# A change to a kernel

A Trainium2 kernel in raw Bass. Each change is traced through the code before it is run; then its result is given, and at the end why.

## The inputs

From the reference program:

~~~python
D_MODEL = 1024
BATCH = 1
SEQ = 1024
DEPTH = 2
DEC_BATCH = 8
DEC_SEQ = 1
PAST_LEN = 2048
PAGE_SIZE = 128
N_A = (DEPTH + 1) // 2
N_B = DEPTH - N_A
A_HEADS = 4
A_INNER = D_MODEL
A_HDIM = A_INNER // A_HEADS
CONV_W = 4
A_CHUNK = 128
B_GROUPS = ((128, 1), (512, 4), (2048, 16))
N_GROUPS = len(B_GROUPS)
B_HEADS = 4
B_HDIM = D_MODEL // 8
B_WIDTH = B_HEADS * B_HDIM
B_BLOCK = 128
N_MEM = 256
M_HEADS = 4
M_HDIM = D_MODEL // 8
M_WIDTH = M_HEADS * M_HDIM
ROPE_THETA = 10000.0
EPS = 1e-6
A_IN = 3 * A_INNER + 2 * M_WIDTH
B_IN = N_GROUPS * B_WIDTH + B_WIDTH + 2 * M_WIDTH
KV_B = N_GROUPS * 2 * B_WIDTH
kernel_name = 'yoco_mlstm_dilated_attn_step'
~~~

The reference program's inputs, by name, type and shape:

~~~text
x_prompt: float32 [1, 1024, 1024]
x_sample: float32 [8, 1, 1024]
mem_prompt: float32 [1, 256, 1024]
state_conv: float32 [1, 8, 3, 1024]
state_C: float32 [1, 8, 4, 256, 256]
state_n: float32 [1, 8, 4, 256]
state_m: float32 [1, 8, 4]
cache_win0: float32 [8, 128, 2, 4, 128]
cache_win1: float32 [8, 512, 2, 4, 128]
cache_win2: float32 [8, 2048, 2, 4, 128]
cache_mem_kv: float32 [2, 8, 256, 2, 4, 128]
g_pre: float32 [2, 1024]
g_post: float32 [2, 1024]
w_in_a: float32 [1, 1024, 4096]
conv_w_a: float32 [1, 4, 1024]
conv_b_a: float32 [1, 1024]
w_q_a: float32 [1, 4, 256, 256]
w_k_a: float32 [1, 4, 256, 256]
w_v_a: float32 [1, 4, 256, 256]
w_if_a: float32 [1, 3072, 8]
b_if_a: float32 [1, 8]
g_hn_a: float32 [1, 1024]
skip_a: float32 [1, 1024]
w_out_a: float32 [1, 1536, 1024]
g_kv: float32 [1024]
w_kv_b: float32 [1024, 3072]
w_in_b: float32 [1, 1024, 3072]
w_out_b: float32 [1, 1024, 1024]
w_mkv: float32 [2, 1024, 1024]
~~~

## The kernel

This version passes the check below. Parts that the changes do not touch are left out, as marked.

~~~python
import itertools
from contextlib import ExitStack
import concourse.bass as bass
from concourse import mybir
F32 = mybir.dt.float32
BF16 = mybir.dt.bfloat16
ALU = mybir.AluOpType
ACT = mybir.ActivationFunctionType
AX = mybir.AxisListType
P = 128
T = 1024
NS = 8
# ... lines 13 to 17 left out
HP = H * NS
# ... lines 19 to 25 left out
ROW_STATE, ROW_CW, ROW_CB, ROW_GPRE, ROW_GPOST, ROW_GHN, ROW_SKIP, ROW_GKV, NROW = 0, 24, 28, 29, 31, 33, 34, 35, 36
# ... lines 27 to 31 left out
        self.sem, self.n = sem, 0
# ... lines 33 to 35 left out
def build(nc, a, o):
    with ExitStack() as ctx:
# ... lines 38 to 40 left out
        def sig(name):
            if name not in signals:
                signals[name] = Signal(ctx.enter_context(nc.semaphore(name)))
            return signals[name]
# ... lines 45 to 54 left out
        XTRA = sb("XTRA", [P, NCH * 3 * CH])
# ... lines 56 to 59 left out
        SM = sb("SM", [P, 660])
# ... lines 61 to 68 left out
        qs_d = dram("sample_query", [5, HP, P])
# ... lines 70 to 100 left out
        SHARE = SM[:, 552:648].rearrange("p (c g h) -> p c g h", c=8, g=3)
# ... lines 102 to 141 left out
        PAIRS = []
        for x, first in (("Azg0", 2 * D), ("Ao1", D + 2 * P), ("Azg1", 2 * D + 2 * P), ("Ao2", D + 4 * P),
                         ("Azg2", 2 * D + 4 * P), ("Ao3", D + 6 * P), ("Aqm01", 3 * D), ("Aqm23", 3 * D + 2 * P),
                         ("Azg3", 2 * D + 6 * P), ("Azm01", 3 * D + 4 * P), ("Azm23", 3 * D + 6 * P)):
            PAIRS.append((x, w_in_a, first, None))
        PA = len(PAIRS)
        for g in range(3):
            for x, w, first, row in (("v", w_kv, 2 * g + 1, ROW_GKV), ("k", w_kv, 2 * g, ROW_GKV), ("q", w_in_b, g, ROW_STATE)):
                for h in (0, 2):
                    PAIRS.append((f"{x}{g}", w, (first * H + h) * P, row))
        for x, first in (("zg", 3), ("qm", 4), ("zm", 5)):
            for h in (0, 2):
                PAIRS.append((x, w_in_b, (first * H + h) * P, ROW_GPRE + 1))
# ... lines 155 to 576 left out
        def stage2_sp(sp):
# ... lines 578 to 581 left out
            for c in range(NCH):
                if c >= 3:
                    sp.wait_ge(sig("ct_done").sem, H * (c - 2))
                sp.dma_start(BS[:, c % 3].rearrange("p h x t -> p (h x t)"),
                             rr_d[c].rearrange("h x t -> (h x t)").partition_broadcast(P))\
                    .then_inc(sig(f"rows{c % 3}_broadcast").sem, 16)
# ... lines 588 to 605 left out
        def stage2_pool(pool):
            for c in range(NCH):
                pool.wait_ge(sig(f"rows{c % 3}_broadcast").sem, 16 * (c // 3 + 1))
# ... lines 609 to 724 left out
        def stage2_dve(dve):
# ... lines 726 to 730 left out
            for n in range(NU + 1):
                if n < NU:
                    c, h, b = n // H, n % H, n % 2
                    if h == 0:
                        dve.wait_ge(sig(f"rows{c % 3}_broadcast").sem, 16 * (c // 3 + 1))
# ... lines 736 to 818 left out
        def gates_sp(sp):
# ... lines 820 to 828 left out
            for h in range(H):
                rows = slice(64 + h * NS, 64 + (h + 1) * NS)
                sp.dma_start(XTRA[rows, 768:1024], a["state_n"][0, :, h, :]).then_inc(sig("pair_inputs").sem, 16)
                sp.dma_start(XTRA[rows, 1792:1793], a["state_m"][0, :, h:h + 1],
                             allow_slow_non_contiguous=True).then_inc(sig("pair_inputs").sem, 16)
        def pair_scalars_dve(dve, part):
            def col(i, n=1):
                return SC32[:, i:i + n]
            def do(ins):
                ins.then_inc(step.up(), 1)
# ... lines 839 to 868 left out
        def pair_scalars_sp(sp):
# ... lines 870 to 874 left out
            for h in range(H):
                rows = slice(64 + h * NS, 64 + (h + 1) * NS)
                sp.dma_start(o["n_s"][0, :, h, :], XTRA[rows, 1536:1792]).then_inc(sig("states_saved").sem, 16)
                sp.dma_start(o["m_s"][0, :, h:h + 1], XTRA[rows, 1796:1797],
# ... lines 879 to 882 left out
        def pairs_stored(i):
            return sig(f"rows{state_buffer(i)}_out").sem, 16 * state_uses(i)
        def pair_load(sp, i):
# ... lines 886 to 889 left out
            elif i >= 3:
# ... lines 891 to 939 left out
        ZG = (4, 5), (14, 15), (4, 5), (4, 5)
# ... lines 941 to 947 left out
        def gated(u):
            return PAIRS[u // 2][0][1] in "oz"
        def gate_applied(kind, n):
            u = 2 * [x[0] for x in PAIRS].index(kind) + n
            return sig("tables_applied").sem, sum(1 for k in range(u + 1) if gated(k))
        TABLES_A = sum(1 for k in range(2 * PA) if gated(k))
# ... lines 954 to 1020 left out
        AVERAGED = PS[:, 3:6, 0:SEG]
# ... lines 1022 to 1057 left out
        def first_copy_act(act, u):
            kind = PAIRS[u // 2][0]
# ... lines 1060 to 1088 left out
        def gate_act(act, u):
            complete(act, u)
            z = tiles2(dest(u), ranges(u)[0], ranges(u)[2])
            nc.scalar.activation(z, z, ACT.Sigmoid if PAIRS[u // 2][0][1] == "o" else ACT.Silu)\
                .then_inc(sig("tables_applied").up(), 1)
# ... lines 1094 to 1145 left out
        def head_dve(dve, x, h):
# ... lines 1147 to 1161 left out
            if n in (10, 11):
                e = n - 10
                dve.wait_ge(job_done.sem, done(f"mean{h}"))
                ins = nc.vector.tensor_tensor(seg3(big(6 * h + e)), seg3(big(6 * h + e)), AVERAGED, ALU.subtract)
                if e == 1:
                    ins.then_inc(job_read["dve"].up(), 1)
# ... lines 1168 to 1176 left out
            if n in (22, 24):
# ... lines 1178 to 1181 left out
                ins = nc.vector.scalar_tensor_tensor(out=y, in0=xc(h, e), scalar=vec(ROW_SKIP, j), in1=y,
                                                     op0=ALU.mult, op1=ALU.add)
                if e == 1:
                    ins.then_inc(sig("y_ready").up(), 1)
            n = x - GATED_3 if h == 3 else n - 25
            if n in (0, 2):
# ... lines 1188 to 1190 left out
                ins = nc.vector.tensor_tensor(big(6 * h + n), big(6 * h + n), big(ZG[h][n]), ALU.mult)
                if n == 1:
                    ins.then_inc(sig("y_ready").up(), 1)
# ... lines 1194 to 1285 left out
        def sample_load(sp, name, n):
# ... lines 1287 to 1294 left out
            elif not whole_group(name, n):
# ... lines 1296 to 1301 left out
            if name == "D" and n % NS == 0:
                sp.wait_ge(sig("query_rows_saved_d").sem, 16 * (n // NS + 1))
# ... lines 1304 to 1361 left out
        def samples_probs_dve(dve, name):
# ... lines 1363 to 1369 left out
            ins = nc.vector.tensor_scalar(row, row, cols[:, 2:3], None, ALU.mult)
            if c["new"]:
                ins.then_inc(step.up(), 1)
                dve.wait_ge(step.sem, step.n)
                ins = nc.vector.tensor_tensor(m["diag"][0:HP, :].rearrange("p (t n) -> p t n", t=nt),
                                              ident[0:HP, 0:HP].unsqueeze(1).to_broadcast([HP, nt, HP]),
                                              row[:, nt * P:nr].unsqueeze(2).to_broadcast([HP, nt, HP]), ALU.mult)
            ins.then_inc(sig("sample_probs").up(), 1)
# ... lines 1378 to 1472 left out
        MEM_A, MEM_B = -1, 3
# ... lines 1474 to 1488 left out
        MEM = {MEM_A: Memory(XTRA[:, 0:2048], XTRA[:, 2048:3072], 2, 3, 6),
               MEM_B: Memory(TRIG[:, 0:2048], WK[:, 7168:8192], 16, 4, 1)}
        def memory_samples(name, l, base, order, tiles, queries, prods, q_row, free, bank=None, misc=TRIG[:, 0:1024]):
            kv = a["cache_mem_kv"][l].rearrange("b (t p) x h d -> b t p x (h d)", p=P)
            samples(name, 2, base, key=lambda b, t: kv[b, t, :, 0, :], value=lambda b, t: kv[b, t, :, 1, :],
                    query=lambda b, t: qs_d[q_row].rearrange("(h b) d -> b h d", b=NS)[b],
# ... lines 1495 to 1510 left out
        def load_memory_kv(sp, l, g):
            sp.dma_start(MEM[g].kv, o["memkv_p"][l, 0].rearrange("(t p) x h d -> p t (x h d)", p=P))\
# ... lines 1513 to 1519 left out
        def memory_keys_pe(pe, g):
            pe.wait_ge(sig("memory_loaded").sem, 16 if g == MEM_A else 32)
            for h in range(H):
                for t in range(2):
                    at = (h % 2) * NMEM + t * P
                    last = nc.tensor.transpose(PS[:, 3 + h // 2, at:at + P], MEM[g].kv[:, t, h * P:(h + 1) * P], ident)
            last.then_inc(sig("memory_keys_turned").up(), 1)
        def memory_keys_act(act, g):
            n = 1 if g == MEM_A else 2
            act.wait_ge(sig("memory_keys_turned").sem, n)
            nc.scalar.activation(MEM[g].keys.rearrange("p (b n) -> p b n", b=2), PS[:, 3:5, :],
                                 ACT.Copy, scale=SCALE).then_inc(sig("memory_keys_ready").up(), 1)
        def memory_query_cols_act(act, g):
            nc.scalar.activation(HSS.rearrange("p (h b) -> p h b", h=H),
                                 cols4(MEM[g].q0, MEM[g].stride, T, W), ACT.Copy).then_inc(sig("query_cols").up(), 1)
# ... lines 1535 to 1537 left out
        def memory_query_act(act, l):
            n = (1, 5)[l]
            act.wait_ge(sig("query_rows_turned").sem, n)
            nc.scalar.activation(ROWS_M[l], PS[0:HP, 5, 0:P], ACT.Copy).then_inc(sig("query_rows_read").up(), 1)
            act.wait_ge(sig("query_rows_read").sem, n)
            act.dma_start(qs_d[l], ROWS_M[l]).then_inc(sig("query_rows_saved").sem, 16)
        def quarter(q):
            return q * 2 * P, (q + 1) * 2 * P
        def memory_silu_act(act, g):
            m = MEM[g]
            for q in range(4):
                lo, hi = quarter(q)
                z = cols4(m.z0, m.stride, lo, hi if q < 3 else W)
                nc.scalar.activation(z, z, ACT.Silu).then_inc(sig("tables_applied").up(), 1)
        def memory_gate_dve(dve, g):
            m = MEM[g]
            for q in range(4):
                if g == MEM_A:
                    for kind in ("Azm01", "Azm23"):
                        dve.wait_ge(*gate_applied(kind, q // 2))
                else:
                    dve.wait_ge(sig("tables_applied").sem, TABLES_A + 5 + q + 1)
                dve.wait_ge(*count("out_read", unit(g, 16)))
                y = cols4(m.q0, m.stride, *quarter(q))
                nc.vector.tensor_tensor(y, y, cols4(m.z0, m.stride, *quarter(q)), ALU.mult).then_inc(sig("ym_ready").up(), 1)
        def step_pe(pe, g, s):
            u = unit(g, s)
            if s < 16:
                i, pair = s // 2, s % 2
                nk = nk_of(g, i)
                if s >= 2:
                    pe.wait_ge(*count("probs_ready", u - 1))
                elif g not in MEM:
                    pe.wait_ge(sig("rotated").sem, 8 * g + 6 + 2 * s)
                    pe.wait_ge(sig("rows_copied").sem, 8 * g + 8)
                    if g == 0:
                        pe.wait_ge(sig("masks_cast").sem, 1)
                else:
                    pe.wait_ge(sig("memory_keys_ready").sem, 1 if g == MEM_A else 2)
                bank = PS[:, 3 + u % 2, :]
                if g not in MEM:
                    nc.tensor.matmul(bank[:, 0:2 * nk], BFC[:, M_ID:M_ID + P], mask_of(g, i),
                                     start=True, stop=False, skip_group_check=True)
                for x in range(2):
                    h = 2 * pair + x
                    q = big(MEM[g].q(h) if g in MEM else q_tile(h), i * P, (i + 1) * P)
                    k = MEM[g].keys[:, h * NMEM:(h + 1) * NMEM] if g in MEM else \
                        big(k_tile(h), (i + 1) * P - nk, (i + 1) * P)
                    last = nc.tensor.matmul(bank[:, x * nk:(x + 1) * nk], q, k, start=(g in MEM), stop=True,
                                            skip_group_check=True)
                last.then_inc(sig("scores_ready").up(), 1)
                yield
            if 1 <= s <= 16:
                w, nk = u - 1, nk_of(g, (s - 1) // 2)
# ... lines 1592 to 1598 stand in the diff
                last.then_inc(sig("probs_turned").up(), 1)
                yield
            if s >= 2:
                w, i, pair = u - 2, (s - 2) // 2, s % 2
                nk = nk_of(g, i)
                n = nk // P
                pe.wait_ge(*count("turned_copied", w + 1))
                if s >= 4:
                    pe.wait_ge(*count("out_read", w - 1))
# ... lines 1608 to 1613 stand in the diff
                        p = PROB_T[:, w % 2, x * nk + t * P:x * nk + (t + 1) * P]
                        out = PS[:, 6 + w % 2, x * P:(x + 1) * P]
                        if g in MEM:
                            v = MEM[g].kv[:, t, 512 + h * P:512 + (h + 1) * P]
                            last = nc.tensor.matmul(out, v, p, start=(t == 0), stop=(t == n - 1))
                        else:
                            v = VN[:, i + 1 - n + t, h * P:(h + 1) * P]
                            last = nc.tensor.matmul(out, p, v, start=(t == 0), stop=(t == n - 1))
                last.then_inc(sig("out_ready").up(), 1)
                yield
        def step_act(act, g, s):
            u = unit(g, s)
            if s < 16:
                nk = nk_of(g, s // 2)
                act.wait_ge(*count("max_ready", u + 1))
                if s >= 2:
                    act.wait_ge(*count("probs_turned", u - 1))
                elif g == MEM_A and s == 0:
                    act.wait_ge(sig("y_ready").sem, 2 * H - 1)
                elif g not in MEM and s == 0:
                    for kn in last_two(g):
                        act.wait_ge(*kn_stored(g, kn))
                negmax, total = stat_of(g, s)
                for x in range(2):
                    last = nc.scalar.activation(PROB[:, u % 2, x * nk:(x + 1) * nk],
                                                PS[:, 3 + u % 2, x * nk:(x + 1) * nk], ACT.Exp,
                                                bias=negmax[:, x:x + 1], accum_out=total[:, x:x + 1])
                last.then_inc(sig("probs_ready").up(), 1)
            if 1 <= s <= 16:
                w, nk = u - 1, nk_of(g, (s - 1) // 2)
                act.wait_ge(*count("probs_turned", w + 1))
                if s >= 3:
                    act.wait_ge(*count("out_ready", w - 1))
                nc.scalar.activation(PROB_T[:, w % 2, 0:2 * nk], PS[:, 5, 0:2 * nk],
                                     ACT.Copy).then_inc(sig("turned_copied").up(), 1)
        def step_dve(dve, g, s):
# ... lines 1650 to 1656 left out
            if g in MEM and s < 16:
# ... lines 1658 to 1665 left out
            if s >= 2:
# ... lines 1667 to 1669 left out
                if g in MEM:
                    m = MEM[g]
                    dst = tiles4(m.q0, m.stride)[:, 2 * pair:2 * pair + 2, i * P:(i + 1) * P]
                    ins = nc.vector.tensor_copy(dst, ps.rearrange("p (h n) -> p h n", h=2))
                else:
# ... lines 1675 to 1678 left out
                    ins = nc.vector.tensor_copy(OUTR[:, i % 2, 2 * P * pair:2 * P * (pair + 1)], ps)
                ins.then_inc(sig("out_read").up(), 1)
# ... lines 1681 to 1688 left out
        BLOCKS = (0, 1, 2, 6, 7, 8, 3, 4, 5)
# ... lines 1690 to 1728 left out
        def rows_saved(x, i):
            n = sum(halves_of(y, j) for y in "AB" for j in range(NB) if j % 2 == i % 2 and nth(y, j) <= nth(x, i))
            return sig(f"rows{i % 2}_out").sem, STATE_ROWS[i % 2] + 16 * n
# ... lines 1732 to 1738 left out
        def save_rows(sp, x, i):
            c, u = OUT[x], BLOCKS[i]
            rows = token_rows(*c.x_out, u)
            for n in range(halves_of(x, i)):
                at = slice(n * D // halves_of(x, i), (n + 1) * D // halves_of(x, i))
                sp.wait_ge(sig("block_sum").sem, nth(x, i) + n)
                sp.dma_start(rows[:, at], c.x(i)[0:rows_of(u), at]).then_inc(rows_saved(x, i)[0], 16)
        def block_products(pe, x, i, kts, after=lambda kt: None):
# ... lines 1747 to 1794 left out
        def columns_turn(pe, x, n, blocks):
            pe.wait_ge(sig("columns_copied").sem, columns_at(x, n))
            for i in blocks:
                lo = (BLOCKS[i] - 6) * P
                rows = rows_of(BLOCKS[i])
                last = nc.tensor.transpose(PS[0:rows, BANKS[i] + n // 4, (n % 4) * P:(n % 4 + 1) * P],
                                           COLUMNS[:, n, lo:lo + rows], ident)
# ... lines 1802 to 2045 left out
        OUTR = WK[:, 7168:8208].rearrange("p (b n) -> p b n", b=2)
        ROWSTAT = WK[:, 8208:8240].rearrange("p (b n) -> p b n", b=4)
        KN = [PROB[:, x, :] for x in range(2)]
        VN = BIG[:, 8 * W:8 * W + 4096].rearrange("p (i n) -> p i n", i=8)
        MERGE = [BIG[:, at:at + 1560].rearrange("p (g n) -> p g n", g=3) for at in (8 * W, 8 * W + 1560, 6 * W)]
        SQB = XTRA[:, 1536:1632].rearrange("p (g n) -> p g n", g=3)
        ROWS_QK, ROWS_V = XTRA[0:HP, 640:896], SM[0:HP, 0:P]
        OWN = [7], [1, 3, 5, 7], list(range(8))
        CLASSES = (1, 4, 8)
# ... lines 2055 to 2080 left out
        NUNIT = 2 * len(PAIRS)
# ... lines 2082 to 2138 left out
        def load_pair(sp, p):
# ... lines 2140 to 2142 left out
                sp.wait_ge(job_done.sem, done("o0_1"))
            if p == 1:
                sp.wait_ge(sig("cq_done").sem, EARLY_STATES)
            _, w, n0, _ = PAIRS[p]
            sp.dma_start(pair_raw(p).rearrange("p k x n -> p k (x n)"),
                         w[:, n0:n0 + 2 * P].rearrange("(k p) n -> p k n", p=P)).then_inc(pair_loaded(p)[0], 16)
        def scale_pair(pool, p):
            pool.wait_ge(*pair_loaded(p))
            raw = pair_raw(p).rearrange("p k x n -> p k (x n)")
            row = PAIRS[p][3]
            for k in (0, 4):
                last = nc.gpsimd.tensor_tensor(raw[:, k:k + 4], raw[:, k:k + 4],
                                               VEC[:, k:k + 4, row:row + 1].to_broadcast([P, 4, 2 * P]), ALU.mult)
            last.then_inc(sig("pool_steps").up(), 1)
            pool.wait_ge(sig("pool_steps").sem, sig("pool_steps").n)
        def scale_quarter_act(act, p, q):
            if q == 0:
                act.wait_ge(*pair_loaded(p))
            row = PAIRS[p][3]
            for k in (2 * q, 2 * q + 1):
                x = pair_raw(p)[:, k].rearrange("p x n -> p (x n)")
                last = nc.scalar.activation(x, x, ACT.Copy, scale=VEC[:, k, row:row + 1])
            if q == 3:
                last.then_inc(sig("scaled_by_act").up(), 1)
        def scaled_pair_at(x):
            p = PA + x // (2 * NPROD) + 1
            return [p] if PA + 2 <= p < len(PAIRS) and x % (2 * NPROD) == 7 else []
        def sum_pair(pool, p):
            if p < PA:
                pool.wait_ge(*pair_loaded(p))
            elif p == PA:
                pool.wait_ge(*product_done(UA - 1, NPROD - 1))
            elif p >= PA + 2:
                pool.wait_ge(*scaled_by_act("pair", p))
            raw = pair_raw(p)
# ... lines 2178 to 2195 stand in the diff
            raw = pair_raw(p)
            a11, a12, a21, a22 = raw[:, 0:4, 0], raw[:, 4:8, 0], raw[:, 0:4, 1], raw[:, 4:8, 1]
            s2, s3, (s4, s4_last) = sums_of(p)
            s2, s3 = quads(s2), quads(s3)
            if n == 0:
                if p == 1:
                    dve.wait_ge(sig("h_turned").sem, NU)
                dve.wait_ge(*pair_loaded(p))
                nc.vector.tensor_tensor(s3, a11, a21, ALU.subtract).then_inc(step.up(), 1)
                return
            dve.wait_ge(step.sem, step.n)
            if n == 1:
                nc.vector.tensor_tensor(a21, a21, a22, ALU.add).then_inc(step.up(), 1)
            elif n == 2:
                nc.vector.tensor_tensor(s2, a21, a11, ALU.subtract).then_inc(step.up(), 1)
            else:
                nc.vector.tensor_tensor(quads(s4), a12[:, 0:3], s2[:, 0:3], ALU.subtract)
                nc.vector.tensor_tensor(s4_last, a12[:, 3], s2[:, 3], ALU.subtract).then_inc(sig("weights_summed").up(), 1)
        def kind_of(u):
            return PAIRS[u // 2][0]
        def turns_by_angle(u):
            return kind_of(u)[0] in "kq" and kind_of(u)[1] in "012"
        def first_unit(kind):
            return 2 * [x[0] for x in PAIRS].index(kind)
        def product_done(u, j):
            return sig("projections_done").sem, NPROD * u + j + 1
        def copied(u, n):
            return sig("projections_copied").sem, 2 * u + n + 1
        U2, U3, C22, C21, C12 = range(5)
        def summed(u, n):
            return sig("sums_by_dve").sem, 5 * u + n + 1
        def complete(engine, u):
            engine.wait_ge(*summed(u, C12))
            engine.wait_ge(*copied(u, 1))
        def dest(u):
            kind = kind_of(u)
            if u < UA:
                return DEST_A[kind]
            t = RAW if turns_by_angle(u) else DEST[kind.rstrip("012") if kind[0] == "v" else kind] + 2 * ((u - UA) // 2 % 2)
            return t, t + 1
        def banks(u):
            return u % 2, 1 - u % 2, 2
        def ranges(u):
            return BOUNDS[layer_of(u)][u % 2]
        def step_slot(a, s):
            if a < 2:
                return 84 * (a + 1) + 5 + 2 * s
            return 257 + 3 * s // 2 if a == 2 else 315 + 4 * s // 3
        def steps_at(x):
            return [(a, s) for a in range(4) for s in range(18) if step_slot(a, s) == x]
        def turns_at(x):
            return [(g, i) for g in range(3) for i in range(8) if 84 * g + 61 + 11 * i // 4 == x]
        def key_slot(n):
            g, j = n // NS, n % NS
            return 84 * (g + 1) + 20 + 7 * j if g < 2 else 265 + 2 * j
# ... lines 2251 to 2257 stand in the diff
            return [c for c in range(8) if 292 + 5 * c // 2 == x]
        SHARES, SCORES_D, PROBS_D, TURN_MKV, QUERY_B, B_KEYS = 284, 283, 286, 314, 315, 316
        def nk_of(a, i):
            if a in MEM:
                return NMEM
            return 2 * P if (a == 0 and i > 0) or (a == 1 and i % 2 == 1) else P
        def mask_of(a, i):
            if a == 2:
                return BFC[:, M_PAIR:M_PAIR + 2 * P]
            both = BFC[:, M_BAND:M_BAND + 4 * P]
            return both if nk_of(a, i) == 2 * P else both.rearrange("p (x n) -> p x n", x=2)[:, :, P:2 * P]
        def stat_of(a, s):
            i, pair = s // 2, s % 2
            if a in MEM:
                return mstat(a, 0, s), mstat(a, 1, s)
            return tuple(ROWSTAT[:, i % 4, at + 2 * pair:at + 2 * pair + 2] for at in (0, 4))
        def out_stored(g, i):
            return sig(f"outputs{i % 2}_saved").sem, 16 * (4 * g + i // 2 + 1)
        def kn_stored(g, kn):
            n = 0
            for gg in range(g + 1):
                n += sum(2 for x in range(len(OWN[gg])) if x % 2 == kn % 2 and (gg < g or x <= kn))
            return sig(f"window_rows{kn % 2}_stored").sem, 16 * n
        def last_two(g):
            return range(max(0, len(OWN[g]) - 2), len(OWN[g]))
        def block_of(g, i, ap):
            if g == 1:
                return ap[i // 2], slice(i % 2 * P, (i % 2 + 1) * P)
            return ap[(0, 0, i)[g]], slice(i * P, (i + 1) * P) if g == 0 else slice(0, P)
        def window_rows(g, i, x):
            w = o[f"win{g}_p"][0].rearrange("(j r) x h d -> x r j (h d)", r=CLASSES[g])[x]
            return w[(0, i // 2, i)[g]]
        def output_rows(g, i):
            w, rows = block_of(g, i, merge_d.rearrange("(j r) g n -> g r j n", r=CLASSES[g])[g])
            return w[rows]
        def turned_v(g, h, i):
            x, rows = block_of(g, i, [natural(big(v_tile(h), 0, T), CLASSES[g])[:, :, r] for r in range(CLASSES[g])])
            return x[:, rows]
# ... lines 2296 to 2301 left out
        samples("D", 3, 16, key=lambda b, t: wins[t][b, :, 0, :], value=lambda b, t: wins[t][b, :, 1, :],
                query=lambda b, t: qs_d[2 + t].rearrange("(h b) d -> b h d", b=NS)[b],
                tiles=FREE_B[0:2], queries=[FREE_B[2], FREE_B[0]], prods=FREE_B[3:4], misc=MISC_B, free=None,
                new=(lambda t: SQB[:, t, :].rearrange("p (h b) -> p h b", h=H), lambda t: KVS[:, t, 0, :],
                     lambda t: KVS[:, t, 1, :]), bank=3, scale=1.0, by_tile=True)
        SMP["D"].update(order=1, small=dict(ss=3, sp=4),
                        values=[[WK[:, at:at + 512] for at in (4096, 4608, 5120)],
                                [WK[:, at:at + 512] for at in (5632, 3072, 3584)]])
        memory_samples("B", 1, 40, 2, FREE_B[0:2] + LATE_B[0:2], [FREE_B[2], LATE_B[2]], [FREE_B[3], LATE_B[3]], 1, None, bank=6, misc=MISC_B)
        SMP["B"].update(small=dict(ss=5, sp=6),
                        values=[[WK[:, at:at + 512], WK[:, at + 512:at + 1024]] for at in (4096, 5120, 0, 1024)])
        count_loads()
        def store_rows(sp, g, i):
            if i not in OWN[g]:
                return
            kn = OWN[g].index(i)
            sp.wait_ge(sig("rows_copied").sem, 8 * g + i + 1)
            for x, src in ((0, KN[kn % 2]), (1, VN[:, i, :])):
                sp.dma_start(window_rows(g, i, x), src).then_inc(sig(f"window_rows{kn % 2}_stored").sem, 16)
        def store_outputs(act, g, i):
            act.wait_ge(*count("out_read", unit(g, 2 * i + 2)))
            act.dma_start(output_rows(g, i), OUTR[:, i % 2, :]).then_inc(sig(f"outputs{i % 2}_saved").sem, 16)
        def load_merge(sp, c):
            if c >= 3:
                sp.wait_ge(sig("merged_turned").sem, c - 2)
            sp.dma_start(MERGE[c % 3], merge_d[c * P:(c + 1) * P]).then_inc(sig(f"merge{c % 3}_loaded").sem, 16)
        def layer_b_sp(sp):
            sp.wait_ge(sig("block_products").sem, NB)
            sp.wait_ge(sig("sample_out_read").sem, 1)
            sp.dma_start(TRIG[:, :], a["c_trig"]).then_inc(sig("layer_b_constants").sem, 16)
            sp.dma_start(MASKF[:, 0:M_PAIR], a["c_masks"][:, 0:M_PAIR]).then_inc(sig("layer_b_constants").sem, 16)
            for n in range(2):
                sp.dma_start(MASKF[n:P:2, M_PAIR:M_END], a["c_masks"][64 * n:64 * (n + 1), M_PAIR:M_END])\
                    .then_inc(sig("layer_b_constants").sem, 16)
            b_units = iter(range(2 * NS))
            for x in range(SLOTS):
                p = PA + x // (2 * NPROD) + 1
                if x % (2 * NPROD) == 0 and PA + 2 <= p < len(PAIRS):
# ... lines 2340 to 2345 stand in the diff
                    sp.wait_ge(*count("out_ready", unit(2, 16)))
                    for b in range(2):
                        value_load(sp, "D", b)
                if x == SHARES:
                    for i in (6, 7):
                        sp.wait_ge(*out_stored(2, i))
                    for g in range(3):
                        sp.dma_start(STATS[:, :, g, :], merge_d.rearrange("(c p) g n -> p c g n", p=P)[:, :, g, 512:520],
                                     allow_slow_non_contiguous=True).then_inc(sig("layer_b_constants").sem, 16)
                    for c in range(3):
                        load_merge(sp, c)
                    sp.wait_ge(sig("rotated").sem, 24)
                    load_memory_kv(sp, 1, MEM_B)
                for c in merged_at(x - 4):
                    if c + 3 < 8:
                        load_merge(sp, c + 3)
                for b in values_at(x - 3):
                    if b + 2 < NS:
                        value_load(sp, "D", b + 2)
                if x >= B_KEYS:
                    if x == B_KEYS:
                        sp.wait_ge(sig("yd_blocks").sem, 8)
                        sp.wait_ge(sig("yd_ready").sem, 1)
                        sp.wait_ge(sig("query_rows_saved").sem, 32)
                    if x % 2 == 0:
                        for n in itertools.islice(b_units, 2):
                            sample_load(sp, "B", n)
            for n in b_units:
                sample_load(sp, "B", n)
            sp.wait_ge(sig("key_sums").sem, SMP["B"]["base"] + 2 * NS)
            for n in range(6, KT):
                load_piece(sp, n)
            sp.wait_ge(*count("out_ready", unit(MEM_B, 16)))
            sp.wait_ge(*product_done(NUNIT - 1, NPROD - 1))
            for b in range(4):
                value_load(sp, "B", b)
# ... lines 2382 to 2451 left out
        def merged_turn_pe(pe, c):
            pe.wait_ge(sig("merged").sem, c + 1)
            if c >= 2:
                pe.wait_ge(sig("yd_blocks").sem, c - 1)
            elif c == 0:
# ... lines 2457 to 2461 left out
        def woven_pe(pe, x):
# ... lines 2463 to 2467 left out
            for g in queries_at(x):
# ... lines 2469 to 2492 left out
        def product_waits(pe, u, j):
            if j == 0:
# ... lines 2495 to 2497 left out
                elif u == UA + 1:
# ... lines 2499 to 2503 left out
            elif j == 1 and u > 0:
                pe.wait_ge(*summed(u - 1, C21))
            elif j == 2:
                pe.wait_ge(*copied(u, 0))
            elif j == 3:
                pe.wait_ge(*summed(u, U2))
            elif j == 4 and u > 0:
                pe.wait_ge(*summed(u - 1, C12))
            elif j == 5:
                pe.wait_ge(*copied(u, 1))
            elif j == 6:
# ... lines 2515 to 2526 left out
                                        start=(k == 0 and j not in (2, 3, 6)), stop=(k == 3), skip_group_check=True)
                if k == 3:
                    last.then_inc(sig("projections_done").up(), 1)
                next(woven, None)
        def layer_b_pe(pe):
            for x in range(SLOTS):
                woven = woven_pe(pe, x)
                product_pe(pe, XA + x, woven)
                for _ in woven:
                    pass
            for x in range(SLOTS, SLOTS + 4):
                for _ in woven_pe(pe, x):
                    pass
            def free0(pe):
                complete(pe, NUNIT - 1)
                pe.wait_ge(sig("yd_ready").sem, 1)
            def free1(pe):
                pe.wait_ge(*count("out_read", unit(MEM_B, 16)))
            out_pe(pe, "B", free0, free1, (sig("out_weights_loaded").sem, 176), (sig("late_weights_loaded").sem, 176))
        def turn_act(act, g, i):
            act.wait_ge(sig("rows_turned").sem, 8 * g + i + 1)
            if i == 0 and g > 0:
                act.wait_ge(*count("out_ready", unit(g - 1, 16)))
            ins = nc.scalar.activation(VN[:, i, :], PS[:, 3 + i % 2, :], ACT.Copy)
            if i in OWN[g]:
                kn = OWN[g].index(i)
                if kn >= 2:
                    act.wait_ge(*kn_stored(g, kn - 2))
                ins = nc.scalar.activation(KN[kn % 2], PS[:, 5 + i % 2, :], ACT.Copy)
            ins.then_inc(sig("rows_copied").up(), 1)
        def query_rows_d_act(act, g):
            if g == 0:
                act.wait_ge(sig("masks_cast").sem, 1)
            else:
                act.wait_ge(sig("query_rows_saved_d").sem, 16 * g)
                act.wait_ge(sig("new_rows_saved").sem, 16 * 8 * g)
# ... lines 2563 to 2573 stand in the diff
            if x >= XA + SLOTS or j not in (0, 2):
                return
            lo, mid, hi = ranges(u)
            n1, n2 = dest(u)
            kind = kind_of(u)
            act.wait_ge(*product_done(u, j))
            if u < UA:
                if j == 0 and u % 2 == 0:
                    first_copy_act(act, u)
            elif j == 0:
                first = u - first_unit(kind)
                if turns_by_angle(u):
                    if rotated_before(u) >= 2:
                        act.wait_ge(sig("rotated").sem, rotated_before(u) - 1)
                elif kind[0] == "v":
                    g = int(kind[1])
                    if g == 0 and first == 2:
                        act.wait_ge(*rows_saved("A", 8))
                    if g > 0 and first == 0:
                        act.wait_ge(sig("rows_turned").sem, 8 * g)
                        act.wait_ge(sig("values_moved").sem, g)
                elif kind == "zm" and first == 2:
                    act.wait_ge(sig("merged_turned").sem, 8)
                elif first == 0:
                    if kind == "zg":
                        act.wait_ge(sig("rows_turned").sem, 24)
                        act.wait_ge(sig("values_moved").sem, 3)
                    elif kind == "qm":
                        act.wait_ge(sig("rotated").sem, 24)
                    else:
                        act.wait_ge(*count("scores_ready", unit(2, 16)))
            nc.scalar.activation(big(n2 if j == 0 else n1, lo, mid), PS[:, banks(u)[0], 0:mid - lo],
                                 ACT.Copy).then_inc(sig("projections_copied").up(), 1)
        def scaled_by_act(kind, n):
            order = [(what, k) for x in range(SLOTS)
                     for what, at in (("pair", scaled_pair_at), ("merge", merged_at), ("value", values_at)) for k in at(x)]
# ... lines 2610 to 2615 left out
                y = MERGE[c % 3][:, 0, h * P:(h + 1) * P]
                last = nc.scalar.activation(y, y, ACT.Copy, scale=SHARE[:, c, 0, h:h + 1])
            last.then_inc(sig("scaled_by_act").up(), 1)
        def layer_b_act(act):
            for x in range(SLOTS + 4):
                if x >= 1:
                    product_copy_act(act, XA + x - 1)
                if x == 2:
                    block_norm_act(act, "A", 8)
                if x == 4:
                    h_copy_act(act, "A", 8)
                for q in range(4):
                    for p in scaled_pair_at(x + 3 - q):
                        scale_quarter_act(act, p, q)
                for g, i in turns_at(x):
                    turn_act(act, g, i)
                for g in queries_at(x):
                    query_rows_d_act(act, g)
                if x == TURN_MKV:
                    for i in (6, 7):
                        act.wait_ge(*out_stored(2, i))
                    memory_keys_act(act, MEM_B)
                    complete(act, first_unit("qm") + 3)
                    memory_query_cols_act(act, MEM_B)
                if x == QUERY_B:
                    act.wait_ge(sig("new_rows_saved").sem, 16 * 24)
                    memory_query_act(act, 1)
                for g, s in steps_at(x):
                    step_act(act, g, s)
                for w, s in steps_at(x - 1):
                    if w < 3 and s >= 3 and s % 2 == 1:
                        store_outputs(act, w, (s - 3) // 2)
                if x == SCORES_D:
                    samples_act(act, "D")
                if x == SHARES + 6:
                    act.wait_ge(sig("shares_steps").sem, 1)
# ... lines 2652 to 2658 stand in the diff
                    z = big(v_tile(h))
                    nc.scalar.activation(z, z, ACT.Silu).then_inc(sig("tables_applied").up(), 1)
                for c in merged_at(x):
                    merged_act(act, c)
                for b in values_at(x):
                    if b == 0:
                        act.wait_ge(sig("small_read").sem, 4)
                    sample_values_act(act, "D", b)
                n = x - QUERY_B - 4
                if n == 0:
                    act.wait_ge(sig("yd_blocks").sem, 8)
                    act.wait_ge(sig("yd_ready").sem, 1)
                if n >= 0 and n % 2 == 0 and n // 2 < 6:
                    load_piece(act, n // 2)
            complete(act, NUNIT - 1)
            act.wait_ge(*product_done(NUNIT - 1, NPROD - 1))
            act.dma_start(OUT["B"].post, a["g_post"][1].partition_broadcast(P)).then_inc(sig("late_weights_loaded").sem, 16)
            memory_silu_act(act, MEM_B)
            samples_act(act, "B")
            samples_turned_act(act, "B")
            out_act(act, "B")
            for kn in last_two(2):
                act.wait_ge(*kn_stored(2, kn))
        def product_sum_dve(dve, x):
            u, j = x // NPROD, x % NPROD
            if x >= XA + SLOTS or j in (0, 2):
                return
            lo, mid, hi = ranges(u)
            n1, n2 = dest(u)
            a_bank, b_bank, c_bank = (PS[:, n, 0:mid - lo] for n in banks(u))
            dve.wait_ge(*product_done(u, j))
            u2, u3 = big(n1, mid, hi), big(n2, lo, mid)
            if j == 1:
                dve.wait_ge(*copied(u, 0))
                ins = nc.vector.tensor_tensor(u2, u3, b_bank, ALU.add)
            elif j == 3:
                ins = nc.vector.tensor_tensor(u3, u3, b_bank, ALU.add)
            elif j == 4:
                dve.wait_ge(*summed(u, U3))
                ins = nc.vector.tensor_tensor(big(n2, mid, hi), u3, c_bank, ALU.add)
            elif j == 5:
                dve.wait_ge(*summed(u, U3))
                ins = nc.vector.tensor_tensor(u3, u3, a_bank, ALU.subtract)
            else:
                dve.wait_ge(*summed(u, U2))
                ins = nc.vector.tensor_tensor(u2, u2, c_bank, ALU.add)
            ins.then_inc(sig("sums_by_dve").up(), 1)
        def rotate_sin(dve, u):
            lo, _, hi = ranges(u)
            n = hi - lo
            complete(dve, u)
            dve.wait_ge(sig("layer_b_constants").sem, 64)
            x, y = (BIG[:, t * W:(t + 2) * W].rearrange("p (t w) -> p t w", t=2)[:, :, lo:hi] for t in (RAW, TURN))
            for p, q in ((0, 64), (64, 0)):
                last = nc.vector.tensor_tensor(y[q:q + 64], x[p:p + 64], TRIG[p:p + 64, W + lo:W + hi]
                                               .rearrange("p (t n) -> p t n", t=1).to_broadcast([64, 2, n]), ALU.mult)
            last.then_inc(step.up(), 1)
            return step.n
        def rotate_cos(dve, u, sin_done):
            lo, _, hi = ranges(u)
            dve.wait_ge(step.sem, sin_done)
            x = BIG[:, RAW * W:(RAW + 2) * W].rearrange("p (t w) -> p t w", t=2)[:, :, lo:hi]
            nc.vector.tensor_tensor(x, x, TRIG[:, lo:hi].rearrange("p (t n) -> p t n", t=1).to_broadcast([P, 2, hi - lo]),
                                    ALU.mult).then_inc(sig("turned_by_angle").up(), 1)
        def shares_dve(dve):
            def do(ins):
                ins.then_inc(step.up(), 1)
                dve.wait_ge(step.sem, step.n)
            dve.wait_ge(sig("layer_b_constants").sem, 112)
            neg, total = STATS[:, :, :, 0:H], STATS[:, :, :, H:2 * H]
            low = neg[:, :, 0, :]
            top = SM[:, 164:196].rearrange("p (c h) -> p c h", c=8)
            do(nc.vector.tensor_tensor(top, neg[:, :, 0, :], neg[:, :, 1, :], ALU.min))
            do(nc.vector.tensor_tensor(top, top, neg[:, :, 2, :], ALU.min))
# ... lines 2733 to 2739 stand in the diff
            do(nc.vector.tensor_tensor(top, total[:, :, 0, :], total[:, :, 1, :], ALU.add))
            do(nc.vector.tensor_tensor(top, top, total[:, :, 2, :], ALU.add))
            do(nc.vector.reciprocal(top, top))
            for g in range(3):
                ins = nc.vector.tensor_tensor(SHARE[:, :, g, :], SHARE[:, :, g, :], top, ALU.mult)
            ins.then_inc(sig("shares_steps").up(), 1)
            dve.wait_ge(sig("shares_steps").sem, 2)
        def merge_dve(dve, c):
            dve.wait_ge(*scaled_by_act("merge", c))
            for g in (1, 2):
                for h in range(H):
                    y, x = (MERGE[c % 3][:, n, h * P:(h + 1) * P] for n in (0, g))
                    last = nc.vector.scalar_tensor_tensor(out=y, in0=x, scalar=SHARE[:, c, g, h:h + 1], in1=y,
                                                          op0=ALU.mult, op1=ALU.add)
                if g == 1:
                    last.then_inc(step.up(), 1)
                    dve.wait_ge(step.sem, step.n)
            last.then_inc(sig("merged").up(), 1)
        def gate_dve(dve, c):
            dve.wait_ge(sig("merged_turned").sem, c + 1)
            if c == 0:
                dve.wait_ge(sig("tables_applied").sem, TABLES_A + 5)
            lo, hi = c * P, (c + 1) * P
            nc.vector.tensor_tensor(cols4(0, 1, lo, hi), PS[:, 5 + c % 2, :].rearrange("p (h n) -> p h n", h=H),
                                    cols4(v_tile(0), 1, lo, hi), ALU.mult).then_inc(sig("yd_blocks").up(), 1)
        def layer_b_dve(dve):
            def do(ins):
                ins.then_inc(step.up(), 1)
                dve.wait_ge(step.sem, step.n)
            def windows_out(ps):
                m = SMP["D"]["m"]
                y = m["qk"][:, 0:HP]
                t = m["qk"][:, HP:2 * HP]
                do(nc.vector.tensor_copy(y, ps))
                for g in range(3):
                    p_new = m["turned"][:, (3 + g) * HP:(4 + g) * HP]
                    do(nc.vector.tensor_tensor(t, p_new, KVS[:, g, 1, :], ALU.mult))
                    ins = nc.vector.tensor_tensor(y, y, t, ALU.add)
                    if g < 2:
                        do(ins)
                ins.then_inc(sig("sample_out_read").up(), 1)
# ... lines 2781 to 2785 left out
            for x in range(SLOTS + 4):
# ... lines 2787 to 2814 left out
                if x == SHARES + 6:
# ... lines 2816 to 2831 left out
        with nc.Block() as block:
            @block.sync
            def _(sp):
# ... lines 2835 to 2842 left out
                for buf in (2, 3):
                    sp.wait_ge(sig(f"rows{buf}_out").sem, STATE_ROWS[buf])
# ... lines 2845 to 2926 left out
~~~

## The check

Each version is built for the chip and then run in the instruction-level simulator with its race detector on. The run must end, and the outputs must be finite and agree with the reference within bounds. A version can fail by a data race, a semaphore race, a deadlock, NaN or inf, wrong values, a read of memory that it has not written, or a refusal by the build. The simulator fills memory that was never written with NaN and refuses most reads of bytes that still belong to an earlier tile.

## Change 1, to the kernel above

~~~diff
--- before.py
+++ after.py
@@ -1592,7 +1592,7 @@
                 pe.wait_ge(*(count("probs_scaled", scaled_steps(g, s)) if g in MEM else count("probs_ready", w + 1)))
                 if s >= 2:
                     pe.wait_ge(*count("turned_copied", w))
-                else:
+                elif g in MEM:
                     pe.wait_ge(sig("query_rows_read").sem, g + 2)
                 for t in range(2 * nk // P):
                     last = nc.tensor.transpose(PS[:, 5, t * P:(t + 1) * P], PROB[:, w % 2, t * P:(t + 1) * P], ident)
@@ -1608,6 +1608,8 @@
                 elif g == MEM_B:
                     pe.wait_ge(sig("yd_blocks").sem, 8)
                     pe.wait_ge(sig("sample_out_read").sem, 2)
+                elif g not in MEM and s == 3:
+                    pe.wait_ge(sig("query_rows_read").sem, g + 2)
                 for x in range(2):
                     h = 2 * pair + x
                     for t in range(n):
@@ -2178,18 +2180,20 @@
             a11, a12, a21, a22 = raw[:, 0:4, 0], raw[:, 4:8, 0], raw[:, 0:4, 1], raw[:, 4:8, 1]
             s2, s3, (s4, s4_last) = sums_of(p)
             s2, s3 = quads(s2), quads(s3)
-            def then(ins):
+            def then(ins, merged=None):
                 ins.then_inc(sig("pool_steps").up(), 1)
                 pool.wait_ge(sig("pool_steps").sem, sig("pool_steps").n)
+                if merged and p == len(PAIRS) - 2:
+                    pool.wait_ge(sig("merged").sem, merged)
             parts = [slice(0, 2), slice(2, 4)] if p < PA else [slice(0, 4)]
             for k in parts:
                 nc.gpsimd.tensor_tensor(s3[:, k], a11[:, k], a21[:, k], ALU.subtract)
             for k in parts:
                 last = nc.gpsimd.tensor_tensor(a21[:, k], a21[:, k], a22[:, k], ALU.add)
-            then(last)
+            then(last, 5)
             for k in parts:
                 last = nc.gpsimd.tensor_tensor(s2[:, k], a21[:, k], a11[:, k], ALU.subtract)
-            then(last)
+            then(last, 6)
             nc.gpsimd.tensor_tensor(quads(s4), a12[:, 0:3], s2[:, 0:3], ALU.subtract)
             nc.gpsimd.tensor_tensor(s4_last, a12[:, 3], s2[:, 3], ALU.subtract).then_inc(sig("weights_summed").up(), 1)
         def sum_pair_dve(dve, p, n):
@@ -2251,7 +2255,7 @@
         def keys_at(x):
             return [n for n in range(3 * NS) if key_slot(n) == x]
         def queries_at(x):
-            return [g for g in range(3) if 84 * (g + 1) + 5 == x]
+            return [g for g in range(3) if 84 * (g + 1) + 8 == x]
         def values_at(x):
             return [b for b in range(NS) if 287 + 3 * b == x]
         def merged_at(x):
@@ -2340,6 +2344,8 @@
                     load_pair(sp, p)
                 for g, i in turns_at(x - 1):
                     store_rows(sp, g, i)
+                for g in queries_at(x - 1):
+                    store_query_rows(sp, g)
                 for n in keys_at(x + 5):
                     sample_load(sp, "D", n)
                 if x == SHARES - 1:
@@ -2563,11 +2569,12 @@
             act.wait_ge(sig("query_rows_turned").sem, g + 2)
             nc.scalar.activation(ROWS_QK, PS[0:HP, 7, 0:2 * P], ACT.Copy)
             nc.scalar.activation(ROWS_V, PS[0:HP, 7, 2 * P:3 * P], ACT.Copy).then_inc(sig("query_rows_read").up(), 1)
-            act.wait_ge(sig("query_rows_read").sem, g + 2)
-            act.dma_start(qs_d[2 + g], ROWS_QK[:, 0:P]).then_inc(sig("query_rows_saved_d").sem, 16)
+        def store_query_rows(sp, g):
+            sp.wait_ge(sig("query_rows_read").sem, g + 2)
+            sp.dma_start(qs_d[2 + g], ROWS_QK[:, 0:P]).then_inc(sig("query_rows_saved_d").sem, 16)
             for x, rows in enumerate((ROWS_QK[:, P:2 * P], ROWS_V)):
                 for h in range(H):
-                    act.dma_start(o[f"win{g}_s"][:, 0, x, h, :], rows[h * NS:(h + 1) * NS, :])\
+                    sp.dma_start(o[f"win{g}_s"][:, 0, x, h, :], rows[h * NS:(h + 1) * NS, :])\
                         .then_inc(sig("new_rows_saved").sem, 16)
         def product_copy_act(act, x):
             u, j = x // NPROD, x % NPROD
@@ -2652,7 +2659,7 @@
                     nc.scalar.activation(SHARE, SHARE, ACT.Exp).then_inc(sig("tables_applied").up(), 1)
                 if x == PROBS_D:
                     samples_turned_act(act, "D")
-                h = x - SHARES - 7
+                h = x - SHARES - 2
                 if h == 0:
                     complete(act, first_unit("zg") + 3)
                 if 0 <= h < H:
@@ -2733,7 +2740,7 @@
             for g in range(3):
                 last = nc.vector.tensor_tensor(SHARE[:, :, g, :], top, neg[:, :, g, :], ALU.subtract)
             last.then_inc(sig("shares_steps").up(), 1)
-            dve.wait_ge(sig("tables_applied").sem, TABLES_A + 1)
+            dve.wait_ge(sig("tables_applied").sem, TABLES_A + 5)
             for g in range(3):
                 ins = nc.vector.tensor_tensor(total[:, :, g, :], total[:, :, g, :], SHARE[:, :, g, :], ALU.mult)
             do(ins)
~~~

### Trace

1. The hunks, in order.
 - `step_pe`, transposes (bank 5): the `query_rows_read` wait at s = 1 stays only for `g in MEM`.
 - `step_pe`, outputs (bank 6 + w % 2): for g in 0..2 the wait `query_rows_read >= g + 2` is added at s == 3.
 - `sum_pair`: Pool waits for `merged` 5 and 6 at p == len(PAIRS) - 2.
 - `queries_at`: slot 84(g+1)+5 becomes 84(g+1)+8.
 - `layer_b_sp`: `store_query_rows` is called for `queries_at(x - 1)`, after `store_rows` and before the `sample_load` of "D".
 - `query_rows_d_act` loses its DMAs. The new SP function issues them, reading ROWS_QK (XTRA) and ROWS_V (SM), writing `qs_d` and `win{g}_s`, and incrementing `query_rows_saved_d` and `new_rows_saved`.
 - `layer_b_act`: four Silu activations on `v_tile(h)` move from slots SHARES+7.. to SHARES+2..
 - `shares_dve`: the `tables_applied` wait goes from TABLES_A + 1 to TABLES_A + 5.

2. Bank 7. The query rows are read from `PS[0:HP, 7, ...]`. For g = 0 and 1, steps s = 0, 1, 2, 3 stand at 84(g+1) + 5, 7, 9, 11, and queries at +8. For g = 2, `257 + 3 * s // 2` gives 257, 258, 260, 261, and queries at 260. Does any output reach bank 7 before ACT has read the rows? At s = 2 the output goes to bank 6 if the unit base is even, as a 16-step unit makes it; at s = 3 it goes to bank 7. The branch for s >= 4 does not catch s == 3, `g == MEM_B` does not match 0..2, so the new `elif` waits for g + 2. This closes on that line.

3. Bank 5 at s = 1. The removed wait could have protected an earlier ACT read of bank 5. At s < 2 PE still executes `pe.wait_ge(sig("rows_copied").sem, 8 * g + 8)`, whose last increment follows all eight `turn_act` calls, and the K copies there read banks 5 and 6. ScalarE is strict FIFO. The group's query rows are in bank 7. Bank 5 is covered.

4. Can ACT and PE block each other at the new query slot? ACT at x = 260 first runs `product_copy_act(act, XA + 259)`, then waits for `query_rows_turned >= 4`. PE issues that turn in `woven_pe` at x = 260. If PE instead ran s = 2 first, its transposes need `probs_ready` of s = 1, which ACT produced at x = 258, and its output needs the copy made in that same ACT step. No cycle of these two follows. Whether the query turn waits for the earlier readers of bank 7 stands in left-out lines.

5. SP now carries the saves. What else on SP waits for them? `sample_load` has, for name "D" and n % NS == 0, `sp.wait_ge(sig("query_rows_saved_d").sem, 16 * (n // NS + 1))`. NS = 8, so the loads n = 0, 8, 16 wait for 16, 32 and 48. They are called by `for n in keys_at(x + 5)`.
 - n = 0: `key_slot` = 84 + 20 = 104, so SP x = 99. The save of g = 0 is at `queries_at(x - 1)`, 84 + 8 = 92, so x = 93. The save comes first.
 - n = 8: key_slot = 168 + 20 = 188, SP x = 183. The save of g = 1 is at 176 + 1 = 177. The save comes first.
 - n = 16: g = 2, j = 0, and the other branch gives 265. SP x = 260. The save of g = 2 is at 84 * 3 + 8 = 260, plus 1, so x = 261. The wait comes first.

6. Is the order inside one iteration able to rescue n = 16? In the iteration x = 260 the new loop asks for `queries_at(259)`, which is empty. Then `keys_at(265)` gives [16] and SP waits for `query_rows_saved_d >= 48`. The only increments of that semaphore in the printed code are the 16 attached to `sp.dma_start(qs_d[2 + g], ...)`, one DMA per g. Those for g = 0 and g = 1 give 32. The third is a later instruction of the same SP queue, at x = 261. A queue's wait precedes its later DMA issue, so SP never reaches it.

7. Could another engine supply the third 16? The diff removes exactly `act.dma_start(qs_d[2 + g], ROWS_QK[:, 0:P])` from ACT. In the previous version ACT issued the save at slot 257 independently of SP's wait at 260, so the wait could be met. ACT now only increments `query_rows_read`. The lines before the wait in `sample_load` are partly left out, but the printed condition holds for n = 16, and `SMP["D"]` has three tiles of eight samples, so n = 16 is a real load. No printed path skips it. SLOTS covers 24 pairs × 14 = 336 slots, so x = 260 and 261 are both inside the loop.

8. Consequences: SP stops in iteration 260. The later pair loads, `load_merge` and the constants for `shares_dve` are on SP and are never issued. PE lacks weights for later pairs, and DVE stays at `layer_b_constants >= 112`.

9. ROWS_QK reuse for the first two groups: ACT for g = 1 waits for `query_rows_saved_d >= 16` and `new_rows_saved >= 128`, and one group issues 2 × 4 = 8 saves of 16 each, which is 128. At g = 2 it waits for 32 and 256, both reachable. SP waits for `query_rows_read >= g + 2` before each read. No race here.

10. The Silu move: SHARES = 284, so h = 0..3 fall at x = 286..289, and the Exp on SHARE is at x = 290. Four Silu and one Exp give TABLES_A + 5, which makes the new DVE wait equal to the completion of Exp. The unit zg + 3 spans slots 273 to 279, so `complete` can be met. The Silus need no `shares_steps`, so no cycle arises.

11. The Pool waits concern pair PA + 22, whose products begin at slot 308. `merged_at` puts c = 4 at 302 and c = 5 at 304 (292 + 5c // 2). Both merges precede slot 308 on ACT, so a cycle is not evident. The exact DVE slots are left out. SP has stopped before this point anyway.

12. Weighing: the new bank 7 guard, the row buffer reuse and the table counts hold. The SP self-wait at x = 260 for a DMA that SP itself issues at x = 261 is certain on every schedule and comes before the later hunks matter. The forecast is a deadlock, with `query_rows_saved_d` at 32 against a wait for 48.

Verdict before the run: it deadlocks (chance of passing: 3 in 100).

### Result

The version deadlocked.

~~~text
DeadlockException: Deadlock detected!
simulate(): machine quiescent with 6 timeline(s) still parked — deadlock:
  Core 0: SP waits for an instruction of its own.
  Core 0: SP is stuck at I-705 (EventSemaphore, just before kernel.py:1307): query_rows_saved_d (Sem165) is 32 and must be >= 48. SP I-708 (DMACopy, kernel.py:2574) would add 16, but comes 2 instructions after this wait, on the same engine.
  Core 0: PL is stuck at I-1524 (EventSemaphore, just before kernel.py:1333): query0_loaded (Sem116) is 384 and must be >= 400. SP I-706 (DMACopy, kernel.py:1307) would add 16, but comes 1 instruction after I-705, where SP is stuck; 7 more instructions would add to it.
  Core 0: DVE is stuck at I-6743 (TensorReduce, kernel.py:1342): key_products (Sem150) is 32 and must be >= 33. PL I-1525 (TensorTensor, kernel.py:1333) would add 1, but comes 1 instruction after I-1524, where PL is stuck; 23 more instructions would add to it.
  Core 0: PE is stuck at I-12609 (EventSemaphore, just before kernel.py:1598): probs_ready (Sem229) is 54 and must be >= 55. ACT I-3548 (Activation, kernel.py:1640) would add 1, but comes 2 instructions after I-3546, where ACT is stuck; 25 more instructions would add to it.
  Core 0: ACT is stuck at I-3546 (EventSemaphore, just before kernel.py:1640): max_ready (Sem228) is 54 and must be >= 55. DVE I-6748 (TensorReduce, kernel.py:1657) would add 1, but comes 3 instructions after I-6743, where DVE is stuck; 25 more instructions would add to it.
~~~

## Trying a fix

Steps 5 and 6 found it: SP's I-705 wants `query_rows_saved_d` at 48, has 32, and its own I-708 follows. The save must precede `sample_load` n = 16 in iteration 260. Calling it for `queries_at(x)` does that and leaves the new slots and SP's role standing.

~~~diff
--- before.py
+++ after.py
@@ -2345,5 +2345,5 @@
                 for g, i in turns_at(x - 1):
                     store_rows(sp, g, i)
-                for g in queries_at(x - 1):
+                for g in queries_at(x):
                     store_query_rows(sp, g)
                 for n in keys_at(x + 5):
~~~

SP now issues the third save at x = 260, before the wait for 48. Its `query_rows_read` wait can be met: the failed run shows ACT at unit 54, slot 266, past the query copy at 260, with SP parked. At 92 and 176 no key load follows in the iteration. The new risk is a fault hidden behind the first, chiefly the Pool waits for `merged` 5 and 6, whose DVE slots are left out; passing is likely. Chance of passing: 86 in 100.

The patched version passed the check.

The run confirms that the save issued above the load ends the deadlock; it was not run on a chip. The patch cures the fault and gives up one iteration of lag: SP now waits in 260 for rows that ACT copies in slot 260. "ACT at unit 54, slot 266" rests on the left-out `unit`. Loading at `keys_at(x + 4)` would also place the save first. No run tested the other hunks alone.

## Why change 1 failed

A queue that waits for its own later instruction never reaches it. Before the change ACT issued the last group's save at slot 257, so SP's wait depended on another engine.

A chip would hang too. The Trainium skill's DMA page says that a semaphore wait happens on the issuing sequencer before dispatch, and here the increment lies behind that wait.

The trace in hindsight. The verdict was right, and steps 5 and 6 decided it. The message prints the two values and the order on SP; the iterations come from the code.

Step 8 is right that SP stops and issues nothing further, but it is false on where PE and DVE stop. "PE lacks weights for later pairs" is not what holds PE, and "DVE stays at `layer_b_constants >= 112`" does not match: DVE is stuck on `key_products` at 32, needing 33, and PE on `probs_ready` at 54, needing 55.

Step 2 took the even unit base as given, since `unit` is not printed. Steps 4 and 11 left doubts on left-out lines. The pass of the patched version answers them for the simulator, as it keeps those hunks. Step 7's claim that n = 16 really loads is borne out by the wait at I-705 and the load at I-706 behind it.

To carry over. When DMAs move from one engine's queue to another that already waits on their semaphore, compute for every group, the last included, the loop iteration of the issue and of the wait on the new queue, and their order inside an iteration.
